# A change to a kernel

A Trainium2 kernel in raw Bass. Each change is traced through the code before it is run; then its result is given, and at the end why.

## The inputs

From the reference program:

~~~python
D_MODEL = 1024
BATCH = 1
SEQ = 256
DEPTH = 2
ATT_HEADS = 8
ATT_QK_DIM = 64
ATT_V_DIM = 2 * ATT_QK_DIM
ATT_QK_WIDTH = ATT_HEADS * 2 * ATT_QK_DIM
ATT_WIDTH = ATT_HEADS * ATT_V_DIM
Q_BLOCK = 128
ROPE_THETA = 10000.0
LAMBDA_STD = 0.1
CONV_WIDTH = D_MODEL
CONV_TAPS = 31
CONV_LN_EPS = 1e-5
RWKV_WIDTH = D_MODEL
RWKV_HEAD_DIM = 64
RWKV_HEADS = RWKV_WIDTH // RWKV_HEAD_DIM
DECAY_LORA = 64
AAA_LORA = 64
GATE_LORA = 128
RWKV_GN_EPS = 64e-5
ATT_IN = 2 * ATT_QK_WIDTH + ATT_WIDTH
CONV_IN = 2 * CONV_WIDTH
RWKV_IN = 3 * RWKV_WIDTH + DECAY_LORA + AAA_LORA + GATE_LORA
N_BRANCH = 3
GATE_IN = N_BRANCH * D_MODEL
C_IN = ATT_IN + CONV_IN + RWKV_IN + GATE_IN
PEER_HEADS = 8
PEER_TOPK = 16
N_KEYS = 128
N_EXPERTS = N_KEYS * N_KEYS
PEER_QUERY_DIM = 256
PEER_HALF = PEER_QUERY_DIM // 2
PEER_CHUNK = 128
NORM_EPS = 1e-6
MAX_POS_OFFSET = 4096
kernel_name = "hybrid_gated_diffattn_conformer_rwkv7_peer"
~~~

The reference program's inputs, by name, type and shape:

~~~text
x: float32 [1, 256, 1024]
c: float32 [1, 1024]
positions: int32 [1, 256]
w_ada: float32 [2, 1024, 6144]
b_ada: float32 [2, 6144]
norm1_g: float32 [2, 1024]
w_in: float32 [2, 1024, 11520]
lam_q1: float32 [2, 64]
lam_k1: float32 [2, 64]
lam_q2: float32 [2, 64]
lam_k2: float32 [2, 64]
att_head_g: float32 [2, 8, 128]
w_att_o: float32 [2, 1024, 1024]
conv_w: float32 [2, 31, 1024]
conv_b: float32 [2, 1024]
conv_ln_g: float32 [2, 1024]
conv_ln_b: float32 [2, 1024]
w_conv_o: float32 [2, 1024, 1024]
rwkv_mu: float32 [2, 3328]
rwkv_w0: float32 [2, 1024]
rwkv_w2: float32 [2, 64, 1024]
rwkv_a0: float32 [2, 1024]
rwkv_a2: float32 [2, 64, 1024]
rwkv_g2: float32 [2, 128, 1024]
rwkv_k_k: float32 [2, 1024]
rwkv_k_a: float32 [2, 1024]
rwkv_r_k: float32 [2, 16, 64]
rwkv_gn_g: float32 [2, 1024]
rwkv_gn_b: float32 [2, 1024]
w_rwkv_o: float32 [2, 1024, 1024]
w_out: float32 [2, 1024, 1024]
norm2_g: float32 [2, 1024]
peer_w_q: float32 [2, 1024, 2048]
peer_key1: float32 [2, 128, 128]
peer_key2: float32 [2, 128, 128]
peer_u: float32 [2, 16384, 1024]
peer_v: float32 [2, 16384, 1024]
final_g: float32 [1024]
~~~

## The kernel

This version passes the check below. Parts that the changes do not touch are left out, as marked.

~~~python
from contextlib import ExitStack
import concourse.bass as bass
from concourse import mybir
import numpy as np
P = 128
T = 256
D = 1024
KD = D // P
TT = T // P
DEPTH = 2
H = 8
RH = 16
HN = 64
TAPS = 31
KEYS = 128
EPS = 1e-6
LN_EPS = 1e-5
GN_EPS = 64e-5
DECAY = float(np.exp(-0.5))
N_ADA, N_Z, N_O = 6 * D // T, 45, 4
ADA = 0
Z = ADA + N_ADA
Z_CONV, Z_RWKV, Z_QK, Z_V, Z_GATE = Z, Z + 8, Z + 21, Z + 29, Z + 33
ATT_O = Z + N_Z
CONV_O = ATT_O + N_O
LORA = CONV_O + N_O
RWKV_O = LORA + 1
W_OUT = RWKV_O + N_O
W_Q = W_OUT + N_O
PEER = W_Q + H * 2 * P // T
CHUNKS = KEYS
BLOCKS = PEER + CHUNKS
SLOTS = 4
BLK = KD * T
PRM = {}
# ... lines 36 to 39 left out
    PRM[_name] = (_n, _n + _w)
    _n += _w
N_PRM = _n
CST = {}
# ... lines 44 to 48 left out
N_CST = _n
LEVELS = 7
GRP = 8
def constants():
    c = np.zeros((P, N_CST), np.float32)
    def put(name, a):
        c[:, CST[name][0]:CST[name][1]] = a
    i, j = np.arange(P)[:, None], np.arange(P)[None, :]
    put("ident", i == j)
    put("ones", 1.0)
    put("head_ones", i // HN == j // HN)
    strict, incl = (i < j), (i <= j)
    put("pair_mask", np.concatenate([strict, incl, strict, incl], 1))
    levels = [((i // (2 * b) == j // (2 * b)) & (i // b % 2 == 0) & (j // b % 2 == 1)) for b in (1, 2, 4, 8, 16, 32, 64)]
    put("merge_mask", np.concatenate(levels, 1))
    put("causal", np.concatenate([np.zeros((P, P)), np.where(j <= i, 0.0, -3.0e38)], 1))
    put("iota", j + 0 * i)
    put("scan_keep", (np.arange(T)[None, :] % P != 0) + 0 * i)
    put("inv_freq", (np.float32(10000.0) ** (-(np.arange(32, dtype=np.float32)) / 32))[np.arange(P) % 32][:, None])
    put("eps", np.array([[EPS, LN_EPS, GN_EPS]]) + 0 * i)
    return c
def two_pi_parts():
    parts, rest = [], 2.0 * np.pi
    for bits in (7, 11, 30):
        e = 2.0 ** (np.floor(np.log2(rest)) - bits)
        p = np.floor(rest / e) * e
        parts.append(float(p))
        rest -= p
    return parts
class Chain:
    def __init__(self, eng, sem):
        self.eng, self.sem, self.n = eng, sem, 0
    def join(self, ins):
        self.n += 1
        ins.then_inc(self.sem, 1)
        self.eng.wait_ge(self.sem, self.n)
def build(nc, stream, prm_dram, cst_dram, pos_dram, c_dram, fg_dram, x_dram, out_dram, dbg=None):
    F32, F32R, I32, U32 = mybir.dt.float32, mybir.dt.float32r, mybir.dt.int32, mybir.dt.uint32
    ACT, ALU = mybir.ActivationFunctionType, mybir.AluOpType
    X = mybir.AxisListType.X
    with ExitStack() as ctx:
        def sb(name, shape, dt=F32):
            return ctx.enter_context(nc.sbuf_tensor(name, shape, dt))
        def sem(name):
            return ctx.enter_context(nc.semaphore(name))
        region_at = -(-nc.sbuf_base // 32) * 32
        R = sb("region", [P, 32768])
        ring = sb("ring", [P, SLOTS, BLK])
        xT = sb("xT", [P, KD, T])
        hT = sb("hT", [P, KD, T])
        cst = sb("cst", [P, N_CST])
        prm = sb("prm", [P, N_PRM])
# ... lines 101 to 107 left out
        small = sb("small", [P, 256])
        route = sb("route", [P, 3, T])
        ps = ctx.enter_context(nc.psum_tensor("ps", [P, 8, 512], F32))
        def K(name):
            return cst[:, CST[name][0]:CST[name][1]]
        def V(name, i=None):
            a, b = PRM[name]
            return prm[:, a:b] if i is None else prm[:, a + i:a + i + 1]
        def view(off, *shape):
            n = int(np.prod(shape))
            ap = R[:, off:off + n]
            if len(shape) == 1:
                return ap
            names = "abcd"[:len(shape)]
            return ap.rearrange(f"p ({' '.join(names)}) -> p {' '.join(names)}", **{k: s for k, s in zip(names, shape)})
        ident, ones, head_ones = K("ident"), K("ones"), K("head_ones")
# ... lines 124 to 143 left out
        AR = view(23040, KD, TT, 2, P)
# ... lines 145 to 152 left out
        XY = view(18944, GRP, 2, P)
# ... lines 154 to 157 left out
        smid = view(32256, 4, HN)
        sqx = view(0, KD, T)
        q2 = view(0, 16, T)
        scs = view(4096, 16, KEYS)
        wk = view(6144, 16, KEYS)
        cand = view(8192, H, 16, 16)
        cwk = view(10240, H, 16, 16)
        eq = view(12288, P, 16)
        tv = view(14336, 16, 16)
        ti = view(14592, 16, 16)
        tif = view(14848, 16, 16)
        top = view(15104, H, 16)
        seli = view(15232, H, 16)
        ab = view(15360, 2, P)
        abf = view(15616, 2, P)
        i12 = view(15872, 3, P)
        C = [view(16384 * tt, KEYS, P) for tt in range(TT)]
        hot = sb("hot", [P, 2, 8, P])
        act_s = hot[:, 0, :, :].rearrange("p a c -> p (a c)").rearrange("p (n t) -> p n t", n=4)
        act_w = hot[:, 1, :, :].rearrange("p a c -> p (a c)").rearrange("p (n t) -> p n t", n=4)
        def peer(name, off, *shape, dt=F32R):
            return nc.alloc_sbuf_tensor_at(name, [P, *shape], dt, offset=region_at + 4 * off)
        h_hi, h_lo = peer("h_hi", 0, KD, T), peer("h_lo", 2048, KD, T)
        u_hi, u_lo = peer("u_hi", 4096, 2, D), peer("u_lo", 6144, 2, D)
        v_hi, v_lo = peer("v_hi", 8192, 4, D), peer("v_lo", 12288, 4, D)
        w_hi, w_lo = peer("w_hi", 16384, 2, T), peer("w_lo", 16896, 2, T)
        c_row = peer("c_row", 17408, 4, T, dt=F32)
        gates_dram = nc.dram_tensor("gate_rows", (KEYS, P, T), F32, kind="Internal").ap()
# ... lines 186 to 188 left out
        stag = sb("stag", [P, 3, 16])
        zero = sb("zero", [P, P])
        landed = [sem(f"block_landed{s}") for s in range(SLOTS)]
        used = sem("block_used")
        bank_read = [sem(f"bank_read{b}") for b in range(4)]
# ... lines 194 to 196 left out
        names = ("squares", "sumsq", "root", "h_ready", "ada_sum", "zraw_read", "glu_ready", "rope_added",
# ... lines 198 to 202 left out
                 "red_mm", "kk_root", "zeroed", "lam_sum", "lam_exp",
                 "att_squares", "conv_act", "lora_act", "gn_squares", "ln_squares", "bonus_prod", "rwkv_out", "merged_ready", "normed",
                 "ln_affine", "decay_sums", "decays", "centred", "top_shifted", "top_exp", "route_ready", "staged",
                 "c_silu", "row_hot", "pool_steps", "gates_stored", "u_hi", "u_lo", "v_hi", "w_raw", "w_hi", "w_split", "mixed", "h_split")
        S = {n: sem(n) for n in names}
        layer_done, layer_go, seen = sem("layer_done"), sem("layer_go"), sem("layer_seen")
        cst_in, first, stored, dbg_s = sem("cst_landed"), sem("first_steps"), sem("stored"), sem("dbg_s")
# ... lines 210 to 213 left out
        def gi(n):
            return n - Z if n < LORA else n - Z - 1
        def bank(n):
            return gi(n) % 4
        def bank_wait(eng, n):
            if gi(n) // 4:
                eng.wait_ge(bank_read[bank(n)], gi(n) // 4)
        def was_read(eng, n):
            eng.wait_ge(bank_read[bank(n)], gi(n) // 4 + 1)
        def pair(n):
            return ps[:, bank(n), :].rearrange("p (a t) -> p a t", a=2)
        def gate_blocks(u, place):
            if place == 0:
                return [Z_GATE + (u if u < 4 else 4 + 2 * (u - 4))]
            return [Z_GATE + 5 + 2 * (u - 4)] if u >= 4 else []
        class Stages:
            def __init__(self, eng):
                self.eng, self.k = eng, 0
            def meet(self):
                self.k += 1
                self.eng.drain().then_inc(stage, 1)
                self.eng.wait_ge(stage, 4 * self.k)
        def layer_end(eng, l, clears=False):
            if not clears:
                eng.drain().then_inc(layer_done, 1)
                eng.wait_ge(layer_go, l + 1)
                eng.sem_inc(seen, 1)
            else:
                eng.drain()
                eng.wait_ge(layer_done, l * 4 + 4)
                eng.sem_inc(seen, 1)
                for s in cleared:
                    eng.sem_clear(s)
                eng.sem_inc(layer_go, 1)
# ... lines 248 to 270 left out
        def _(pe):
            mm = nc.tensor.matmul
            def arrived(n):
                pe.wait_ge(landed[n % SLOTS], 16 * (n // SLOTS + 1))
            def project(n, src, token_major=False):
                arrived(n)
                bank_wait(pe, n)
                w, o = blk[n % SLOTS], pair(n)
                for a in range(2):
                    for k in range(KD):
                        if token_major:
                            ins = mm(o[:, a, :], src[:, k, a * P:(a + 1) * P], w[:, k, :], start=k == 0, stop=k == KD - 1)
                        else:
                            ins = mm(o[:, a, :], w[:, k, a * P:(a + 1) * P], src[:, k, :], start=k == 0, stop=k == KD - 1)
                ins.then_inc(used, 1)
            def norm_sum(count):
                pe.wait_ge(S["squares"], count)
                for k in range(KD):
                    ins = mm(ps[:, 4, 0:T], ones, sqx[:, k, :], start=k == 0, stop=k == KD - 1)
                ins.then_inc(S["sumsq"], 1)
            def head_sums(src, w):
                for k in range(KD):
                    ins = mm(ps[:, 4 + k // 2, (k % 2) * T:(k % 2 + 1) * T], w, src[:, k, :], start=True, stop=True)
                ins.then_inc(S["red_mm"], 1)
            def total_sum(src):
                for k in range(KD):
                    ins = mm(ps[:, 4, 0:T], ones, src[:, k, :], start=k == 0, stop=k == KD - 1)
                ins.then_inc(S["red_mm"], 1)
            pe.wait_ge(cst_in, 64)
            with pe.Fori(0, DEPTH) as l:
# ... lines 301 to 454 left out
                st.meet()
                norm_sum(2)
                pe.wait_ge(S["h_ready"], 2)
                for n in range(W_Q, PEER):
                    project(n, hT)
                st.meet()
                for tt in range(TT):
                    if tt:
                        pe.wait_ge(S["key_read"], 1)
                    for i in range(16):
                        kT = prm[:, PRM["keys"][0] + (i % 2) * KEYS:PRM["keys"][0] + (i % 2 + 1) * KEYS]
                        ins = mm(ps[:, 4 + i // 4, (i % 4) * P:(i % 4 + 1) * P], q2[:, i, tt * P:(tt + 1) * P], kT, start=True, stop=True)
                    ins.then_inc(S["key_mm"], 1)
                for tt in range(TT):
                    pe.wait_ge(S["route_ready"], tt + 1)
                    if tt:
                        pe.wait_ge(S["route_copied"], 1)
                    for i in range(3):
                        ins = nc.tensor.transpose(ps[:, 0, i * P:(i + 1) * P], i12[:, i, :], ident)
                    ins.then_inc(S["route_T"], 1)
                st.meet()
                with pe.Fori(0, T // 16) as g:
                    for q in range(4):
                        pe.wait_ge(S["hot_ready"], g * 4 + (q + 1))
                        pe.wait_ge(S["row_hot"], g * 4 + (q + 2))
                        pe.wait_ge(S["gates_copied"], g * 4 + (q + 1))
                        for t in range(4):
# ... lines 482 to 485 left out
                for b in range(4):
                    mm(ps[:, 4 + b, :], zero[:, :], K("pair_mask"), start=True, stop=False, skip_group_check=True)
                pe.wait_ge(S["h_split"], 1)
                def scores(c, g=0):
                    pe.wait_ge(S["u_lo"], 4 * g + (c + 1))
                    if c >= 4:
                        pe.wait_ge(S["s_gelu"], 4 * g + (c - 3))
                    for k in range(KD):
                        uh, ul = (u[:, c % 2, k * P:(k + 1) * P] for u in (u_hi, u_lo))
                        for i, (x, y) in enumerate(((uh, h_hi), (uh, h_lo), (ul, h_hi))):
                            ins = mm(ps[:, c % 4, 0:T], x, y[:, k, :], start=k == 0 and i == 0, stop=k == KD - 1 and i == 2)
                    ins.then_inc(S["s_ready"], 1)
                def mix(c, g=0):
                    pe.wait_ge(used, 4 * g + (PEER + c + 1))
                    pe.wait_ge(S["w_split"], 4 * g + (c + 1))
                    for k in range(KD):
                        vh, vl = (v[:, c % 4, k * P:(k + 1) * P] for v in (v_hi, v_lo))
                        for x, y in ((vh, w_hi), (vh, w_lo), (vl, w_hi)):
                            ins = mm(ps[:, 4 + k // 2, (k % 2) * T:(k % 2 + 1) * T], x, y[:, c % 2, :],
                                     start=False, stop=False, skip_group_check=True)
                    ins.then_inc(S["mixed"], 1)
# ... lines 507 to 524 left out
        def _(act):
            A = nc.scalar.activation
            def norm_root(count):
                A(sqx, xT[:, :, :], ACT.Square).then_inc(S["squares"], 1)
                act.wait_ge(S["sumsq"], count)
                A(rstd[:, :], ps[:, 4, 0:T], ACT.Sqrt, bias=eps[0], scale=1.0 / D).then_inc(S["root"], 1)
# ... lines 531 to 534 left out
            with act.Fori(0, DEPTH) as l:
# ... lines 536 to 560 left out
                def gate(n):
                    i = n - Z_GATE
                    act.wait_ge(used, n + 1)
                    A(gates[:, 2 * i:2 * i + 2, :], pair(n), ACT.Sigmoid).then_inc(bank_read[bank(n)], 1)
# ... lines 565 to 625 left out
                for g in range(4):
# ... lines 627 to 631 left out
                    for tt in range(TT):
                        e = g * TT + tt
                        act.wait_ge(S["rhs_mm"], e + 1)
                        A(rhs_u[:, 0:4, :], ps[:, 6, 0:T].rearrange("p (s i) -> p s i", s=4), ACT.Copy).then_inc(S["rhs_copied"], 1)
                        act.wait_ge(S["u_mm"], e + 1)
                        A(uu[:, 0:4, :], ps[:, 7, 0:T].rearrange("p (s i) -> p s i", s=4), ACT.Copy).then_inc(S["u_copied"], 1)
                        act.wait_ge(S["y_mm"], e + 1)
                        A(yT[:, 2 * g:2 * g + 2, tt * P:(tt + 1) * P], ps[:, 6, 0:T].rearrange("p (s q) -> p s q", s=2),
                          ACT.Copy).then_inc(S["y_copied"], 1)
                st.meet()
                act.wait_ge(S["centred"], 1)
# ... lines 643 to 645 left out
                    .then_inc(S["root"], 1)
                st.meet()
                norm_root(2)
                for i in range(8):
                    n = W_Q + i
                    act.wait_ge(used, n + 1)
                    A(q2[:, 2 * i:2 * i + 2, :], pair(n), ACT.Copy).then_inc(bank_read[bank(n)], 1)
                st.meet()
                for tt in range(TT):
                    act.wait_ge(S["key_mm"], tt + 1)
                    if tt:
                        act.wait_ge(S["route_ready"], 1)
                    A(scs, ps[:, 4:8, :].rearrange("p b (a t) -> p (b a) t", a=4), ACT.Copy).then_inc(S["key_read"], 1)
                    act.wait_ge(S["top_shifted"], tt + 1)
                    A(top, top, ACT.Exp).then_inc(S["top_exp"], 1)
                    act.wait_ge(S["route_T"], tt + 1)
                    A(route[:, :, tt * P:(tt + 1) * P], ps[:, 0, 0:3 * P].rearrange("p (i t) -> p i t", i=3), ACT.Copy)\
                        .then_inc(S["route_copied"], 1)
                st.meet()
                act.sem_inc(S["gates_copied"], 4)
                for tt in range(TT):
# ... lines 667 to 669 left out
                            A(C[tt][:, :, bass.ds(g * 16 + 4 * q, 4)], ps[:, q, :].rearrange("p (t i) -> p i t", t=4), ACT.Copy)\
                                .then_inc(S["gates_copied"], 1)
                    act.wait_ge(S["gates_copied"], 4 + P // 4 * (tt + 1))
                    act.dma_start(gates_dram[:, :, tt * P:(tt + 1) * P].rearrange("i p t -> p i t"), C[tt]).then_inc(S["gates_stored"], 16)
                act.wait_ge(S["gates_stored"], 32)
                st.meet()
                for c in range(2):
                    act.dma_start(c_row[:, c, :], gates_dram[c]).then_inc(row_in[c], 16)
                def split_hi(c, which, g=0):
                    slot = (PEER + c) % SLOTS
                    if which == "u":
                        act.wait_ge(landed[slot], 16 * g + 16 * ((PEER + c) // SLOTS + 1))
                        if c >= 2:
                            act.wait_ge(S["s_ready"], 4 * g + (c - 1))
                        A(u_hi[:, c % 2, :], ring[:, slot, 0:D], ACT.Copy).then_inc(S["u_hi"], 1)
                    else:
                        if c >= 4:
                            act.wait_ge(S["mixed"], 4 * g + (c - 3))
                        A(v_hi[:, c % 4, :], ring[:, slot, D:], ACT.Copy).then_inc(S["v_hi"], 1)
                def gelu(c, g=0, more=True):
                    if c >= 2:
                        act.wait_ge(S["w_split"], 4 * g + (c - 1))
                    if more:
                        i = (c + 2) % 4
                        act.dma_start(c_row[:, i, :], gates_dram[4 * g + (c + 2)]).then_inc(row_in[i], 16)
                    act.wait_ge(S["s_ready"], 4 * g + (c + 1))
                    A(act_s[:, c % 4, :], ps[:, c % 4, 0:T], ACT.Gelu).then_inc(S["s_gelu"], 1)
                def act_step(i, g=0):
                    if i + 1 >= 0:
                        gelu(i + 1, g, more=i + 3 < CHUNKS)
                    if i + 3 < CHUNKS:
                        split_hi(i + 3, "u", g)
                    if 0 <= i + 2 < CHUNKS:
                        split_hi(i + 2, "v", g)
                for i in range(-3, 2):
                    act_step(i)
                with act.Fori(0, CHUNKS // 4 - 2) as g:
                    for i in range(2, 6):
                        act_step(i, g)
                for i in range(CHUNKS - 6, CHUNKS - 1):
# ... lines 710 to 714 left out
        def _(dve):
            vec = nc.vector
            def modulate(which, shift, count, gains=None):
                dve.wait_ge(S["root"], count)
                ch.join(vec.reciprocal(rstd[:, :], rstd[:, :]))
                for k in range(KD):
                    g1 = gs[:, which, k:k + 1] if gains is None else gains[:, k:k + 1]
                    ins = vec.scalar_tensor_tensor(hT[:, k, :], xT[:, k, :], g1, rstd[:, :], ALU.mult, ALU.mult)
                if shift is None:
                    ins.then_inc(S["normed"], 1)
                    return
                ch.join(ins)
                for k in range(KD):
                    ins = vec.tensor_scalar(hT[:, k, :], hT[:, k, :], ada[:, shift + k:shift + k + 1], None, ALU.add)
                ins.then_inc(S["h_ready"], 1)
# ... lines 730 to 750 left out
            with dve.Fori(0, DEPTH) as l:
# ... lines 752 to 782 left out
                def taps(a, b):
                    for tap in range(a, b):
                        for k in range(KD):
                            if tap == 0:
                                ins = vec.tensor_scalar(cy[:, k, :], upad[:, k, 0:T], V("conv_w", k), V("conv_b", k), ALU.mult, ALU.add)
                            else:
                                ins = vec.scalar_tensor_tensor(cy[:, k, :], upad[:, k, tap:tap + T], V("conv_w", tap * KD + k),
                                                               cy[:, k, :], ALU.mult, ALU.add)
                        ch.join(ins)
# ... lines 792 to 966 left out
                for i in range(4):
                    n = RWKV_O + i
                    t = sg[:, 2 * i:2 * i + 2, :]
                    dve.wait_ge(used, n + 1)
                    vec.tensor_tensor(t, pair(n), gates[:, 16 + 2 * i:18 + 2 * i, :], ALU.mult).then_inc(bank_read[bank(n)], 1)
                    was_read(dve, n)
                    ins = vec.tensor_tensor(merged[:, 2 * i:2 * i + 2, :], merged[:, 2 * i:2 * i + 2, :], t, ALU.add)
                ins.then_inc(S["merged_ready"], 1)
                for i in range(4):
                    n = W_OUT + i
                    dve.wait_ge(used, n + 1)
                    for a in range(2):
                        k = 2 * i + a
                        ins = vec.scalar_tensor_tensor(xT[:, k, :], pair(n)[:, a, :], gate1[:, 0, k:k + 1], xT[:, k, :], ALU.mult, ALU.add)
                    ins.then_inc(bank_read[bank(n)], 1)
                st.meet()
                modulate(1, 24, 4)
                st.meet()
                for tt in range(TT):
                    dve.wait_ge(S["key_read"], tt + 1)
                    for i in range(16):
                        ins = vec.max(tv[:, i, 0:8], scs[:, i, :])
                    ch.join(ins)
                    tiu = ti.bitcast(U32)
                    for i in range(16):
                        vec.max_index(tiu[:, i, 0:8], tv[:, i, 0:8], scs[:, i, :])
                        ins = vec.match_replace(wk[:, i, :], tv[:, i, 0:8], scs[:, i, :], -3.0e38)
                    ch.join(ins)
                    for i in range(16):
                        ins = vec.max(tv[:, i, 8:16], wk[:, i, :])
                    ch.join(ins)
                    for i in range(16):
                        ins = vec.max_index(tiu[:, i, 8:16], tv[:, i, 8:16], wk[:, i, :])
                    ch.join(ins)
                    tvh = tv.rearrange("p (h c) k -> p h c k", c=2)
                    ch.join(vec.tensor_copy(tif, tiu))
                    for h in range(H):
                        ins = vec.tensor_tensor(cand[:, h, :, :], tvh[:, h, 0, :].rearrange("p (a o) -> p a o", o=1).broadcast_to([P, 16, 16]),
                                                tvh[:, h, 1, :].rearrange("p (o a) -> p o a", o=1).broadcast_to([P, 16, 16]), ALU.add)
                    ch.join(ins)
                    cf = cand.rearrange("p h a b -> p h (a b)")
                    wf = cwk.rearrange("p h a b -> p h (a b)")
                    selu = seli.bitcast(U32)
                    for h in range(H):
                        ins = vec.max(top[:, h, 0:8], cf[:, h, :])
                    ch.join(ins)
                    for h in range(H):
                        vec.max_index(selu[:, h, 0:8], top[:, h, 0:8], cf[:, h, :])
                        ins = vec.match_replace(wf[:, h, :], top[:, h, 0:8], cf[:, h, :], -3.0e38)
                    ch.join(ins)
                    for h in range(H):
                        ins = vec.max(top[:, h, 8:16], wf[:, h, :])
                    ch.join(ins)
                    for h in range(H):
                        ins = vec.max_index(selu[:, h, 8:16], top[:, h, 8:16], wf[:, h, :])
                    ch.join(ins)
                    ch.join(vec.tensor_copy(small[:, 40:48], top[:, :, 0]))
                    vec.tensor_tensor(top, top, small[:, 40:48].rearrange("p (h o) -> p h o", o=1).broadcast_to([P, H, 16]), ALU.subtract)\
                        .then_inc(S["top_shifted"], 1)
                    abu, sf = ab.bitcast(U32), selu.rearrange("p h k -> p (h k)")
                    vec.tensor_scalar(abu[:, 0, :], sf, 4, None, ALU.logical_shift_right)
                    ch.join(vec.tensor_scalar(abu[:, 1, :], sf, 15, None, ALU.bitwise_and))
                    ch.join(vec.tensor_copy(abf, abu))
                    if tt:
                        dve.wait_ge(S["route_T"], 1)
                    tih = tif.rearrange("p (h c) k -> p h c k", c=2)
                    for c in range(2):
                        io = K("iota")[:, 0:16].rearrange("p (o k) -> p o k", o=1).broadcast_to([P, P, 16])
                        ch.join(vec.tensor_tensor(eq, io, abf[:, c, :].rearrange("p (k o) -> p k o", o=1).broadcast_to([P, P, 16]), ALU.is_equal))
                        for h in range(H):
                            e8 = eq[:, 16 * h:16 * h + 16, :]
                            ins = vec.tensor_tensor(e8, e8, tih[:, h, c, :].rearrange("p (o k) -> p o k", o=1).broadcast_to([P, 16, 16]), ALU.mult)
                        ch.join(ins)
                        ch.join(vec.tensor_reduce(i12[:, c, :], eq, X, ALU.add))
                    dve.wait_ge(S["top_exp"], tt + 1)
                    ch.join(vec.tensor_reduce(small[:, 48:56], top, X, ALU.add))
                    ch.join(vec.reciprocal(small[:, 48:56], small[:, 48:56]))
                    vec.tensor_tensor(i12[:, 2, :].rearrange("p (h k) -> p h k", h=H), top,
                                      small[:, 48:56].rearrange("p (h o) -> p h o", o=1).broadcast_to([P, H, 16]), ALU.mult)\
                        .then_inc(S["route_ready"], 1)
                    dve.wait_ge(S["route_ready"], tt + 1)
                st.meet()
                with dve.Fori(0, T // 16) as g:
                    dve.wait_ge(S["row_hot"], g * 4 + 1)
                    vec.tensor_copy(stag[:, :, :], route[:, :, bass.ds(g * 16, 16)]).then_inc(S["staged"], 1)
                    dve.wait_ge(S["staged"], g + 1)
                    for q in range(4):
                        dve.wait_ge(S["gates_copied"], g * 4 + (q + 3))
                        for t in range(4):
                            u = 4 * q + t
                            s = u % 8
                            ins = vec.tensor_scalar(hot[:, 0, s, :], K("iota"), stag[:, 0, u:u + 1], stag[:, 2, u:u + 1],
                                                    ALU.is_equal, ALU.mult)
                        ins.then_inc(S["hot_ready"], 1)
                    dve.wait_ge(S["hot_ready"], g * 4 + 4)
                st.meet()
                ch.join(vec.tensor_copy(h_hi[:, :, :], hT[:, :, :]))
                vec.tensor_tensor(h_lo[:, :, :], hT[:, :, :], h_hi[:, :, :].bitcast(F32), ALU.subtract).then_inc(S["h_split"], 1)
                def split_lo(c, which, g=0):
                    slot = (PEER + c) % SLOTS
                    if which == "u":
                        dve.wait_ge(S["u_hi"], 4 * g + (c + 1))
                        vec.tensor_tensor(u_lo[:, c % 2, :], ring[:, slot, 0:D], u_hi[:, c % 2, :].bitcast(F32), ALU.subtract)\
                            .then_inc(S["u_lo"], 1)
                    else:
                        dve.wait_ge(S["v_hi"], 4 * g + (c + 1))
                        vec.tensor_tensor(v_lo[:, c % 4, :], ring[:, slot, D:], v_hi[:, c % 4, :].bitcast(F32), ALU.subtract)\
                            .then_inc(used, 1)
                def weigh(c, g=0):
                    dve.wait_ge(row_in[c % 4], 16 * g + 16 * (c // 4 + 1))
                    dve.wait_ge(S["s_gelu"], 4 * g + (c + 1))
                    w = act_w[:, c % 2, :]
                    vec.tensor_tensor(w, act_s[:, c % 4, :], c_row[:, c % 4, :], ALU.mult).then_inc(S["w_raw"], 1)
                    if c >= 2:
                        dve.wait_ge(S["mixed"], 4 * g + (c - 1))
                    dve.wait_ge(S["w_raw"], 4 * g + (c + 1))
                    vec.tensor_copy(w_hi[:, c % 2, :], w).then_inc(S["w_hi"], 1)
                    dve.wait_ge(S["w_hi"], 4 * g + (c + 1))
                    vec.tensor_tensor(w_lo[:, c % 2, :], w, w_hi[:, c % 2, :].bitcast(F32), ALU.subtract).then_inc(S["w_split"], 1)
                def dve_step(i, g=0):
                    if i + 1 >= 0:
                        weigh(i + 1, g)
                    if i + 3 < CHUNKS:
                        split_lo(i + 3, "u", g)
                    if 0 <= i + 2 < CHUNKS:
                        split_lo(i + 2, "v", g)
# ... lines 1093 to 1109 left out
        def _(pool):
            gp = nc.gpsimd
            with pool.Fori(0, DEPTH) as l:
# ... lines 1113 to 1123 left out
                for g in range(4):
                    pool.wait_ge(S["pairs_masked"], (g + 1) * GRP)
                    for lev in range(LEVELS):
                        lm = K("merge_mask")[:, lev * P:(lev + 1) * P].rearrange("p (o q) -> p o q", o=1).broadcast_to([P, 4, P])
                        for half in range(2):
# ... lines 1129 to 1132 left out
                                pool.wait_ge(S["dxy_added"], e - 1)
                            hs = slice(half * 4, half * 4 + 4)
                            gp.tensor_tensor(Ct[:, hs, :], Gm[:, hs, 0, :], lm, ALU.mult).then_inc(S["ct_ready"], 1)
                for _ in range(4):
                    st.meet()
                pool.sem_inc(S["row_hot"], 1)
                with pool.Fori(0, T // 16) as g:
                    for q in range(4):
# ... lines 1141 to 1143 left out
                        pool.sem_inc(S["pool_steps"], 1)
                        for t in range(4):
                            u = 4 * q + t
                            ins = gp.tensor_scalar(hot[:, 1, u % 8, :], K("iota"), stag[:, 1, u:u + 1], None, ALU.is_equal)
                        ins.then_inc(S["row_hot"], 1)
                for _ in range(2):
                    st.meet()
                layer_end(pool, l, clears=True)
def lay_out(inputs):
    f = lambda n: np.asarray(inputs[n])
    L = DEPTH
    stream = np.empty((L * BLOCKS, P, BLK), np.float32)
    def tiles(w):
        n = w.shape[1] // T
        return w.reshape(KD, P, n, T).transpose(2, 1, 0, 3).reshape(n, P, BLK)
# ... lines 1159 to 1170 left out
    prm = np.zeros((L, P, N_PRM), np.float32)
# ... lines 1172 to 1184 left out
        def put(name, a):
            prm[l, :, PRM[name][0]:PRM[name][1]] = a
# ... lines 1187 to 1206 left out
def kernel(**inputs):
    import concourse.bacc as _bacc
    from concourse.bass_utils import run_bass_kernel_spmd as _run
    nc = _bacc.Bacc("TRN2", target_bir_lowering=False, num_devices=1)
    arrays = lay_out(inputs)
    args = [nc.dram_tensor(f"in_{n}", a.shape, mybir.dt.from_np(a.dtype), kind="ExternalInput").ap() for n, a in arrays.items()]
    out = nc.dram_tensor("out", (P, KD, T), mybir.dt.float32, kind="ExternalOutput").ap()
    build(nc, *args, out)
    r = _run(nc, [{f"in_{n}": a for n, a in arrays.items()}], core_ids=[0])
    return np.ascontiguousarray(r.results[0]["out"].transpose(2, 1, 0).reshape(1, T, D))
~~~

## The check

Each version is built for the chip and then run in the instruction-level simulator with its race detector on. The run must end, and the outputs must be finite and agree with the reference within bounds. A version can fail by a data race, a semaphore race, a deadlock, NaN or inf, wrong values, a read of memory that it has not written, or a refusal by the build. The simulator fills memory that was never written with NaN and refuses most reads of bytes that still belong to an earlier tile.

## Change 1, to the kernel above

~~~diff
--- before.py
+++ after.py
@@ -49,6 +49,8 @@
 N_CST = _n
 LEVELS = 7
 GRP = 8
+EARLY = 16
+VEC_ROWS = ((0,), (0, 1))
 def constants():
     c = np.zeros((P, N_CST), np.float32)
     def put(name, a):
@@ -158,19 +160,19 @@
         smid = view(32256, 4, HN)
         sqx = view(0, KD, T)
         q2 = view(0, 16, T)
-        scs = view(4096, 16, KEYS)
-        wk = view(6144, 16, KEYS)
-        cand = view(8192, H, 16, 16)
-        cwk = view(10240, H, 16, 16)
-        eq = view(12288, P, 16)
-        tv = view(14336, 16, 16)
-        ti = view(14592, 16, 16)
-        tif = view(14848, 16, 16)
-        top = view(15104, H, 16)
-        seli = view(15232, H, 16)
-        ab = view(15360, 2, P)
-        abf = view(15616, 2, P)
-        i12 = view(15872, 3, P)
+        scs = view(4096, H, 4, KEYS)
+        wk = view(8192, 4, KEYS)
+        cand = view(8704, TT, 16, 16)
+        cwk = view(9216, TT, 16, 16)
+        tv = view(9728, 2 * TT * H, 16)
+        ti = view(10240, 2 * TT * H, 16)
+        tif = view(10752, 2 * TT * H, 16)
+        top = view(11264, TT * H, 16)
+        seli = view(11520, TT * H, 16)
+        ab = view(11776, 2, T)
+        abf = view(12288, 2, T)
+        i12 = view(12800, TT, 3, P)
+        eq = view(16384, 2, T, 16)
         C = [view(16384 * tt, KEYS, P) for tt in range(TT)]
         hot = sb("hot", [P, 2, 8, P])
         act_s = hot[:, 0, :, :].rearrange("p a c -> p (a c)").rearrange("p (n t) -> p n t", n=4)
@@ -203,7 +205,7 @@
                  "red_mm", "kk_root", "zeroed", "lam_sum", "lam_exp",
                  "att_squares", "conv_act", "lora_act", "gn_squares", "ln_squares", "bonus_prod", "rwkv_out", "merged_ready", "normed",
                  "ln_affine", "decay_sums", "decays", "centred", "top_shifted", "top_exp", "route_ready", "staged",
-                 "c_silu", "row_hot", "pool_steps", "gates_stored", "u_hi", "u_lo", "v_hi", "w_raw", "w_hi", "w_split", "mixed", "h_split")
+                 "c_silu", "row_hot", "pool_steps", "gates_stored", "first_stored", "u_hi", "u_lo", "v_hi", "w_raw", "w_hi", "w_split", "mixed", "h_split")
         S = {n: sem(n) for n in names}
         layer_done, layer_go, seen = sem("layer_done"), sem("layer_go"), sem("layer_seen")
         cst_in, first, stored, dbg_s = sem("cst_landed"), sem("first_steps"), sem("stored"), sem("dbg_s")
@@ -455,23 +457,26 @@
                 st.meet()
                 norm_sum(2)
                 pe.wait_ge(S["h_ready"], 2)
-                for n in range(W_Q, PEER):
-                    project(n, hT)
-                st.meet()
+                def key_scores(h):
+                    was_read(pe, W_Q + h)
+                    if h >= 4:
+                        pe.wait_ge(S["key_read"], h - 3)
+                    for tt in range(TT):
+                        for c in range(2):
+                            kT = prm[:, PRM["keys"][0] + c * KEYS:PRM["keys"][0] + (c + 1) * KEYS]
+                            ins = mm(ps[:, 4 + h % 4, (2 * tt + c) * P:(2 * tt + c + 1) * P], q2[:, 2 * h + c, tt * P:(tt + 1) * P], kT,
+                                     start=True, stop=True)
+                    ins.then_inc(S["key_mm"], 1)
+                for h in range(H):
+                    project(W_Q + h, hT)
+                    if h:
+                        key_scores(h - 1)
+                key_scores(H - 1)
+                pe.wait_ge(S["route_ready"], 1)
                 for tt in range(TT):
-                    if tt:
-                        pe.wait_ge(S["key_read"], 1)
-                    for i in range(16):
-                        kT = prm[:, PRM["keys"][0] + (i % 2) * KEYS:PRM["keys"][0] + (i % 2 + 1) * KEYS]
-                        ins = mm(ps[:, 4 + i // 4, (i % 4) * P:(i % 4 + 1) * P], q2[:, i, tt * P:(tt + 1) * P], kT, start=True, stop=True)
-                    ins.then_inc(S["key_mm"], 1)
-                for tt in range(TT):
-                    pe.wait_ge(S["route_ready"], tt + 1)
-                    if tt:
-                        pe.wait_ge(S["route_copied"], 1)
-                    for i in range(3):
-                        ins = nc.tensor.transpose(ps[:, 0, i * P:(i + 1) * P], i12[:, i, :], ident)
-                    ins.then_inc(S["route_T"], 1)
+                    for j in range(3):
+                        ins = nc.tensor.transpose(ps[:, tt, j * P:(j + 1) * P], i12[:, tt, j, :], ident)
+                ins.then_inc(S["route_T"], 1)
                 st.meet()
                 with pe.Fori(0, T // 16) as g:
                     for q in range(4):
@@ -646,21 +651,19 @@
                     .then_inc(S["root"], 1)
                 st.meet()
                 norm_root(2)
-                for i in range(8):
-                    n = W_Q + i
-                    act.wait_ge(used, n + 1)
-                    A(q2[:, 2 * i:2 * i + 2, :], pair(n), ACT.Copy).then_inc(bank_read[bank(n)], 1)
-                st.meet()
-                for tt in range(TT):
-                    act.wait_ge(S["key_mm"], tt + 1)
-                    if tt:
-                        act.wait_ge(S["route_ready"], 1)
-                    A(scs, ps[:, 4:8, :].rearrange("p b (a t) -> p (b a) t", a=4), ACT.Copy).then_inc(S["key_read"], 1)
-                    act.wait_ge(S["top_shifted"], tt + 1)
-                    A(top, top, ACT.Exp).then_inc(S["top_exp"], 1)
-                    act.wait_ge(S["route_T"], tt + 1)
-                    A(route[:, :, tt * P:(tt + 1) * P], ps[:, 0, 0:3 * P].rearrange("p (i t) -> p i t", i=3), ACT.Copy)\
-                        .then_inc(S["route_copied"], 1)
+                for h in range(H + 1):
+                    if h < H:
+                        n = W_Q + h
+                        act.wait_ge(used, n + 1)
+                        A(q2[:, 2 * h:2 * h + 2, :], pair(n), ACT.Copy).then_inc(bank_read[bank(n)], 1)
+                    if h:
+                        act.wait_ge(S["key_mm"], h)
+                        A(scs[:, h - 1, :, :], ps[:, 4 + (h - 1) % 4, :].rearrange("p (a t) -> p a t", a=4), ACT.Copy).then_inc(S["key_read"], 1)
+                act.wait_ge(S["top_shifted"], 1)
+                A(top, top, ACT.Exp).then_inc(S["top_exp"], 1)
+                act.wait_ge(S["route_T"], 1)
+                A(route.rearrange("p i (a t) -> p a i t", a=2), ps[:, 0:2, 0:3 * P].rearrange("p a (i t) -> p a i t", i=3), ACT.Copy)\
+                    .then_inc(S["route_copied"], 1)
                 st.meet()
                 act.sem_inc(S["gates_copied"], 4)
                 for tt in range(TT):
@@ -670,8 +673,14 @@
                             A(C[tt][:, :, bass.ds(g * 16 + 4 * q, 4)], ps[:, q, :].rearrange("p (t i) -> p i t", t=4), ACT.Copy)\
                                 .then_inc(S["gates_copied"], 1)
                     act.wait_ge(S["gates_copied"], 4 + P // 4 * (tt + 1))
-                    act.dma_start(gates_dram[:, :, tt * P:(tt + 1) * P].rearrange("i p t -> p i t"), C[tt]).then_inc(S["gates_stored"], 16)
-                act.wait_ge(S["gates_stored"], 32)
+                    to = gates_dram[:, :, tt * P:(tt + 1) * P].rearrange("i p t -> p i t")
+                    if tt == 0:
+                        act.dma_start(to, C[0]).then_inc(S["gates_stored"], 16)
+                    else:
+                        act.dma_start(to[:, :EARLY], C[1][:, :EARLY]).then_inc(S["first_stored"], 16)
+                        act.dma_start(to[:, EARLY:], C[1][:, EARLY:]).then_inc(S["gates_stored"], 16)
+                act.wait_ge(S["gates_stored"], 16)
+                act.wait_ge(S["first_stored"], 16)
                 st.meet()
                 for c in range(2):
                     act.dma_start(c_row[:, c, :], gates_dram[c]).then_inc(row_in[c], 16)
@@ -703,6 +712,7 @@
                         split_hi(i + 2, "v", g)
                 for i in range(-3, 2):
                     act_step(i)
+                act.wait_ge(S["gates_stored"], 32)
                 with act.Fori(0, CHUNKS // 4 - 2) as g:
                     for i in range(2, 6):
                         act_step(i, g)
@@ -981,70 +991,70 @@
                     ins.then_inc(bank_read[bank(n)], 1)
                 st.meet()
                 modulate(1, 24, 4)
-                st.meet()
-                for tt in range(TT):
-                    dve.wait_ge(S["key_read"], tt + 1)
-                    for i in range(16):
-                        ins = vec.max(tv[:, i, 0:8], scs[:, i, :])
+                tiu, selu = ti.bitcast(U32), seli.bitcast(U32)
+                for h in range(H):
+                    dve.wait_ge(S["key_read"], h + 1)
+                    four = [(tt, c, tt * 16 + 2 * h + c, scs[:, h, 2 * tt + c, :]) for tt in range(TT) for c in range(2)]
+                    for tt, c, i, x in four:
+                        ins = vec.max(tv[:, i, 0:8], x)
                     ch.join(ins)
-                    tiu = ti.bitcast(U32)
-                    for i in range(16):
-                        vec.max_index(tiu[:, i, 0:8], tv[:, i, 0:8], scs[:, i, :])
-                        ins = vec.match_replace(wk[:, i, :], tv[:, i, 0:8], scs[:, i, :], -3.0e38)
+                    for tt, c, i, x in four:
+                        vec.max_index(tiu[:, i, 0:8], tv[:, i, 0:8], x)
+                        ins = vec.match_replace(wk[:, 2 * tt + c, :], tv[:, i, 0:8], x, -3.0e38)
                     ch.join(ins)
-                    for i in range(16):
-                        ins = vec.max(tv[:, i, 8:16], wk[:, i, :])
+                    for tt, c, i, x in four:
+                        ins = vec.max(tv[:, i, 8:16], wk[:, 2 * tt + c, :])
                     ch.join(ins)
-                    for i in range(16):
-                        ins = vec.max_index(tiu[:, i, 8:16], tv[:, i, 8:16], wk[:, i, :])
+                    for tt, c, i, x in four:
+                        vec.max_index(tiu[:, i, 8:16], tv[:, i, 8:16], wk[:, 2 * tt + c, :])
+                    for tt in range(TT):
+                        i = tt * 16 + 2 * h
+                        ins = vec.tensor_tensor(cand[:, tt, :, :], tv[:, i, :].rearrange("p (a o) -> p a o", o=1).broadcast_to([P, 16, 16]),
+                                                tv[:, i + 1, :].rearrange("p (o a) -> p o a", o=1).broadcast_to([P, 16, 16]), ALU.add)
                     ch.join(ins)
-                    tvh = tv.rearrange("p (h c) k -> p h c k", c=2)
-                    ch.join(vec.tensor_copy(tif, tiu))
-                    for h in range(H):
-                        ins = vec.tensor_tensor(cand[:, h, :, :], tvh[:, h, 0, :].rearrange("p (a o) -> p a o", o=1).broadcast_to([P, 16, 16]),
-                                                tvh[:, h, 1, :].rearrange("p (o a) -> p o a", o=1).broadcast_to([P, 16, 16]), ALU.add)
+                    cf, wf = (a.rearrange("p t a b -> p t (a b)") for a in (cand, cwk))
+                    for tt in range(TT):
+                        ins = vec.max(top[:, tt * H + h, 0:8], cf[:, tt, :])
                     ch.join(ins)
-                    cf = cand.rearrange("p h a b -> p h (a b)")
-                    wf = cwk.rearrange("p h a b -> p h (a b)")
-                    selu = seli.bitcast(U32)
-                    for h in range(H):
-                        ins = vec.max(top[:, h, 0:8], cf[:, h, :])
+                    for tt in range(TT):
+                        m = tt * H + h
+                        vec.max_index(selu[:, m, 0:8], top[:, m, 0:8], cf[:, tt, :])
+                        ins = vec.match_replace(wf[:, tt, :], top[:, m, 0:8], cf[:, tt, :], -3.0e38)
                     ch.join(ins)
-                    for h in range(H):
-                        vec.max_index(selu[:, h, 0:8], top[:, h, 0:8], cf[:, h, :])
-                        ins = vec.match_replace(wf[:, h, :], top[:, h, 0:8], cf[:, h, :], -3.0e38)
+                    for tt in range(TT):
+                        ins = vec.max(top[:, tt * H + h, 8:16], wf[:, tt, :])
                     ch.join(ins)
-                    for h in range(H):
-                        ins = vec.max(top[:, h, 8:16], wf[:, h, :])
+                    for tt in range(TT):
+                        m = tt * H + h
+                        ins = vec.max_index(selu[:, m, 8:16], top[:, m, 8:16], wf[:, tt, :])
                     ch.join(ins)
-                    for h in range(H):
-                        ins = vec.max_index(selu[:, h, 8:16], top[:, h, 8:16], wf[:, h, :])
-                    ch.join(ins)
-                    ch.join(vec.tensor_copy(small[:, 40:48], top[:, :, 0]))
-                    vec.tensor_tensor(top, top, small[:, 40:48].rearrange("p (h o) -> p h o", o=1).broadcast_to([P, H, 16]), ALU.subtract)\
-                        .then_inc(S["top_shifted"], 1)
-                    abu, sf = ab.bitcast(U32), selu.rearrange("p h k -> p (h k)")
-                    vec.tensor_scalar(abu[:, 0, :], sf, 4, None, ALU.logical_shift_right)
-                    ch.join(vec.tensor_scalar(abu[:, 1, :], sf, 15, None, ALU.bitwise_and))
-                    ch.join(vec.tensor_copy(abf, abu))
-                    if tt:
-                        dve.wait_ge(S["route_T"], 1)
-                    tih = tif.rearrange("p (h c) k -> p h c k", c=2)
-                    for c in range(2):
-                        io = K("iota")[:, 0:16].rearrange("p (o k) -> p o k", o=1).broadcast_to([P, P, 16])
-                        ch.join(vec.tensor_tensor(eq, io, abf[:, c, :].rearrange("p (k o) -> p k o", o=1).broadcast_to([P, P, 16]), ALU.is_equal))
-                        for h in range(H):
-                            e8 = eq[:, 16 * h:16 * h + 16, :]
-                            ins = vec.tensor_tensor(e8, e8, tih[:, h, c, :].rearrange("p (o k) -> p o k", o=1).broadcast_to([P, 16, 16]), ALU.mult)
-                        ch.join(ins)
-                        ch.join(vec.tensor_reduce(i12[:, c, :], eq, X, ALU.add))
-                    dve.wait_ge(S["top_exp"], tt + 1)
-                    ch.join(vec.tensor_reduce(small[:, 48:56], top, X, ALU.add))
-                    ch.join(vec.reciprocal(small[:, 48:56], small[:, 48:56]))
-                    vec.tensor_tensor(i12[:, 2, :].rearrange("p (h k) -> p h k", h=H), top,
-                                      small[:, 48:56].rearrange("p (h o) -> p h o", o=1).broadcast_to([P, H, 16]), ALU.mult)\
-                        .then_inc(S["route_ready"], 1)
-                    dve.wait_ge(S["route_ready"], tt + 1)
+                def by_group(a):
+                    return a.rearrange("p (m o) -> p m o", o=1).broadcast_to([P, TT * H, 16])
+                ch.join(vec.tensor_copy(small[:, 40:56], top[:, :, 0]))
+                vec.tensor_tensor(top, top, by_group(small[:, 40:56]), ALU.subtract).then_inc(S["top_shifted"], 1)
+                abu, sf = ab.bitcast(U32), selu.rearrange("p m k -> p (m k)")
+                vec.tensor_copy(tif, tiu)
+                vec.tensor_scalar(abu[:, 0, :], sf, 4, None, ALU.logical_shift_right)
+                ch.join(vec.tensor_scalar(abu[:, 1, :], sf, 15, None, ALU.bitwise_and))
+                ch.join(vec.tensor_copy(abf, abu))
+                tih = tif.rearrange("p (m c) k -> p m c k", c=2)
+                io = K("iota")[:, 0:16].rearrange("p (o k) -> p o k", o=1).broadcast_to([P, T, 16])
+                for c in range(2):
+                    ins = vec.tensor_tensor(eq[:, c], io, abf[:, c, :].rearrange("p (k o) -> p k o", o=1).broadcast_to([P, T, 16]), ALU.is_equal)
+                ch.join(ins)
+                for c in range(2):
+                    e4 = eq[:, c].rearrange("p (m k) j -> p m k j", k=16)
+                    key = tih[:, :, c, :].rearrange("p m (o k) -> p m o k", o=1).broadcast_to([P, TT * H, 16, 16])
+                    ins = vec.tensor_tensor(e4, e4, key, ALU.mult)
+                ch.join(ins)
+                for c in range(2):
+                    for tt in range(TT):
+                        ins = vec.tensor_reduce(i12[:, tt, c, :], eq[:, c, tt * P:(tt + 1) * P, :], X, ALU.add)
+                dve.wait_ge(S["top_exp"], 1)
+                ch.join(vec.tensor_reduce(small[:, 56:72], top, X, ALU.add))
+                ch.join(vec.reciprocal(small[:, 56:72], small[:, 56:72]))
+                vec.tensor_tensor(i12[:, :, 2, :].rearrange("p t (h k) -> p t h k", h=H), top.rearrange("p (t h) k -> p t h k", t=TT),
+                                  by_group(small[:, 56:72]).rearrange("p (t h) k -> p t h k", t=TT), ALU.mult).then_inc(S["route_ready"], 1)
                 st.meet()
                 with dve.Fori(0, T // 16) as g:
                     dve.wait_ge(S["row_hot"], g * 4 + 1)
@@ -1054,14 +1064,16 @@
                         dve.wait_ge(S["gates_copied"], g * 4 + (q + 3))
                         for t in range(4):
                             u = 4 * q + t
-                            s = u % 8
-                            ins = vec.tensor_scalar(hot[:, 0, s, :], K("iota"), stag[:, 0, u:u + 1], stag[:, 2, u:u + 1],
+                            if t in VEC_ROWS[q % 2]:
+                                vec.tensor_scalar(hot[:, 1, u % 8, :], K("iota"), stag[:, 1, u:u + 1], None, ALU.is_equal)
+                            ins = vec.tensor_scalar(hot[:, 0, u % 8, :], K("iota"), stag[:, 0, u:u + 1], stag[:, 2, u:u + 1],
                                                     ALU.is_equal, ALU.mult)
                         ins.then_inc(S["hot_ready"], 1)
                     dve.wait_ge(S["hot_ready"], g * 4 + 4)
-                st.meet()
+                dve.wait_ge(S["gates_stored"], 16)
                 ch.join(vec.tensor_copy(h_hi[:, :, :], hT[:, :, :]))
                 vec.tensor_tensor(h_lo[:, :, :], hT[:, :, :], h_hi[:, :, :].bitcast(F32), ALU.subtract).then_inc(S["h_split"], 1)
+                st.meet()
                 def split_lo(c, which, g=0):
                     slot = (PEER + c) % SLOTS
                     if which == "u":
@@ -1133,7 +1145,7 @@
                                 pool.wait_ge(S["dxy_added"], e - 1)
                             hs = slice(half * 4, half * 4 + 4)
                             gp.tensor_tensor(Ct[:, hs, :], Gm[:, hs, 0, :], lm, ALU.mult).then_inc(S["ct_ready"], 1)
-                for _ in range(4):
+                for _ in range(3):
                     st.meet()
                 pool.sem_inc(S["row_hot"], 1)
                 with pool.Fori(0, T // 16) as g:
@@ -1144,7 +1156,8 @@
                         pool.sem_inc(S["pool_steps"], 1)
                         for t in range(4):
                             u = 4 * q + t
-                            ins = gp.tensor_scalar(hot[:, 1, u % 8, :], K("iota"), stag[:, 1, u:u + 1], None, ALU.is_equal)
+                            if t not in VEC_ROWS[q % 2]:
+                                ins = gp.tensor_scalar(hot[:, 1, u % 8, :], K("iota"), stag[:, 1, u:u + 1], None, ALU.is_equal)
                         ins.then_inc(S["row_hot"], 1)
                 for _ in range(2):
                     st.meet()
~~~

### Trace

1. Hunks in order.
 - Constants: `EARLY = 16`, `VEC_ROWS`.
 - Views: routing scratch is repacked at R offsets 4096 to 13568, with `eq` at 16384 to 24576.
 - Names: a new semaphore `first_stored`.
 - PE: `key_scores(h)` interleaved with projections (banks 4 to 7); six transposes into banks 0 and 1; one meet removed.
 - ACT routing: q2 and `scs` copies interleaved, one `Exp`, one `route` copy, one meet removed.
 - ACT stores: C[0] on `gates_stored`; C[1] split over `first_stored` and `gates_stored`; waits of 16, 16 and a later 32.
 - DVE: top-k per head, both token tiles batched, one meet removed; some `hot[:, 1]` rows added; `h_hi`/`h_lo` moved before a meet behind `gates_stored` 16.
 - Pool: meets 4 to 3; some rows skipped.

2. Views in floats: q2 0–4096, scs 4096–8192, wk –8704, cand –9216, cwk –9728, tv –10240, ti –10752, tif –11264, top –11520, seli –11776, ab –12288, abf –12800, i12 12800–13568, eq 16384–24576. Nothing overlaps, and all stays within 32768. C[0] and C[1] cover this area, but are written only after the next meet.

3. Meets. PE, ACT and DVE each lose the one between projection and routing, and Pool goes from 4 to 3. The `4 * self.k` counts stay aligned. DVE still meets once after the gate loop, only later in its stream.

4. Could `key_scores` overwrite a bank in use? Head 0 takes bank 4, which `norm_sum(2)` used. `was_read(pe, W_Q)` needs ACT's q2 copy, queued behind the `Sqrt` that reads bank 4; ACT is strict FIFO per the Trainium skill's PSUM page, and `h_ready` already descends from `root`. Head 4 reuses bank 4 and waits `key_read` 1; head 7 waits 4, the read of head 3. Each is the right count.

5. Could that pipeline deadlock? PE runs project 0, project 1, scores 0, project 2, scores 1. ACT copies q2 pair 0, pair 1, then waits `key_mm` 1, which scores 0 raises once pair 0 is read. A middle trip: project 4 needs the read of project 0; scores 4 needs `key_read` 1, which ACT gave at h=1. The tail: `key_scores(7)` needs pair 7, copied before ACT waits `key_mm` 7, already raised. ACT then meets `key_mm` 8. No cycle.

6. Top-k on DVE. For h=0, `scs[:, 0, 2*tt+c, :]` matches the PSUM columns `(2 * tt + c) * P`. tv slot `tt*16+2h+c` gives pairs i, i+1. Each write-to-read step (max, replace, second max, cand, top) passes a `ch.join`. wk and cand reuse at h=1 follows several joins. The last head ends with a join before `small[:, 40:56]` is made.

7. Index expansion. `selu` flattens to tt*128+16h+k, and `tih` has m = tt*8+h, c, k. `eq * key` broadcasts over the slot dimension and keeps j last, so the reduce picks the right key. Operands have at most three free dimensions. The four i12 reduces precede two joins and the `route_ready` increment. PE waits 1, then transposes into banks 0 and 1, whose last q2 reads are ordered through `key_read`. The `route` copy has shape [P,2,3,128] on both sides.

8. Split one-hot rows. Even q: DVE does t=0, Pool t=1..3. Odd q: DVE t=0,1, Pool t=2,3. Pool's t=3 always sets `ins`. PE waits both `hot_ready` and `row_hot`. Reuse at step s: DVE waits `gates_copied` s+3, and with the initial 4 this means s−1 real copies, so step s−2, the same half of `hot`, is consumed. `stag` rewriting waits `row_hot` 4g+1 and DVE's own `hot_ready` 4g+4. Pool's own waits (1141–1143) are left out; they are unchanged.

9. C[1] split. C[1] keys from 16 on start at 16384 + 16·128 = 18432. `w_hi`, `w_lo` and `c_row` end at 17408 + 4·256 = 18432. So the part still being stored is not overwritten. Loads before the wait for 32: act_step up to i=1 calls `gelu(2)`, loading row 4, below 16. Space and rows fit.

10. Who can satisfy `gates_stored` >= 16? ACT does `act.dma_start(to, C[0]).then_inc(S["gates_stored"], 16)`, then builds tile 1, then `act.dma_start(to[:, EARLY:], C[1][:, EARLY:]).then_inc(S["gates_stored"], 16)`. No line between them waits for the first transfer. ACT's waits follow both issues: `act.wait_ge(S["gates_stored"], 16)`, then `first_stored` 16. Two transfers are outstanding on one semaphore, and 16 is half their total of 32. Before the change the only wait was 32, which neither transfer alone could meet.

11. Does the queue order close this? Both are on ACT's HWDGE. The Trainium skill's DMA page states completion is not FIFO per issuing engine, and that two DMAs in flight sharing one semaphore can pass a lower threshold on mixed increments. `first_stored` is raised only by the store of C[1]'s first 16 keys, and DVE does not wait for it before its writes. Tile 1's PE and ACT work takes time, but orders nothing against a DMA.

12. Does DVE close it by waiting earlier? DVE's `dve.wait_ge(S["gates_stored"], 16)` follows its last `hot_ready` wait of 64. ACT needs nothing from DVE after that, so the late store may be issued before, during or after that wait. Its increments can therefore meet DVE's wait too.

13. What hangs on it: `h_hi` and `h_lo` write floats 0–4096, which C[0]'s store reads. These writes rest on that ambiguous 16. The writes would be a data race too, but the wait itself comes first.

14. `first_stored` clearing: the list `cleared` is left out (210–213), so no verdict rests on it. The later wait of 32 on ACT is sound, since it takes both full increments.

15. Weighing: the rest of the routing rewrite traces clean. The fault is the wait for 16 on `gates_stored` while two 16-increment stores are unordered, present on every schedule as a missing order whatever the timing. The forecast is a semaphore race in the first layer's gate stage; the overwrite of C[0]'s bytes is the consequence. Residual doubt is whether the detector treats two stores from one queue as completing in order.

Verdict before the run: it fails with a semaphore race (chance of passing: 15 in 100).

### Result

The version failed with a semaphore race.

~~~text
SemaphoreRace: Activation (I-3924) increments semaphore 190:gates_stored from 16 to 32 and is not ordered after DVE (I-5630)'s wait for it >= 16, which can be met by Activation (I-3870) (incremented it to 16) and also by this update: on hardware the wait may pass after either.
~~~

## Trying a fix

Steps 10 and 12 of the trace found this: I-3870 is the C[0] store, I-3924 the late C[1] store that takes 190:gates_stored from 16 to 32, and I-5630 DVE's wait for 16. ACT's printed wait for 16 has the same slip. A repair must keep the late increment off the semaphore of both waits.

~~~diff
--- before.py
+++ after.py
@@ -676,10 +676,9 @@
                     to = gates_dram[:, :, tt * P:(tt + 1) * P].rearrange("i p t -> p i t")
                     if tt == 0:
-                        act.dma_start(to, C[0]).then_inc(S["gates_stored"], 16)
+                        act.dma_start(to, C[0]).then_inc(S["first_stored"], 16)
                     else:
                         act.dma_start(to[:, :EARLY], C[1][:, :EARLY]).then_inc(S["first_stored"], 16)
                         act.dma_start(to[:, EARLY:], C[1][:, EARLY:]).then_inc(S["gates_stored"], 16)
-                act.wait_ge(S["gates_stored"], 16)
-                act.wait_ge(S["first_stored"], 16)
+                act.wait_ge(S["first_stored"], 32)
                 st.meet()
                 for c in range(2):
@@ -713,5 +712,5 @@
                 for i in range(-3, 2):
                     act_step(i)
-                act.wait_ge(S["gates_stored"], 32)
+                act.wait_ge(S["gates_stored"], 16)
                 with act.Fori(0, CHUNKS // 4 - 2) as g:
                     for i in range(2, 6):
@@ -1071,5 +1070,5 @@
                         ins.then_inc(S["hot_ready"], 1)
                     dve.wait_ge(S["hot_ready"], g * 4 + 4)
-                dve.wait_ge(S["gates_stored"], 16)
+                dve.wait_ge(S["first_stored"], 32)
                 ch.join(vec.tensor_copy(h_hi[:, :, :], hT[:, :, :]))
                 vec.tensor_tensor(h_lo[:, :, :], hT[:, :, :], h_hi[:, :, :].bitcast(F32), ALU.subtract).then_inc(S["h_split"], 1)
~~~

Both early waits now take 32 on first_stored, the whole of C[0] and the first 16 keys of C[1]; the late store alone raises gates_stored to 16. No wait can pass on a partial mixture. DVE waits for one more store, but ACT issues it without needing DVE, so no cycle arises. The remaining risks are the left-out clearing list, which likely takes in first_stored, and a fault elsewhere in the routing rewrite that the first message hid. Chance of passing: 84 in 100.

The patched version passed the check.

The run confirms that the message is gone and no other fault shows; the patched version was not run on a chip. The patch cures the fault, but orders DVE more than needed: the writes of `h_hi` and `h_lo` fall only on bytes of C[0], yet now wait for C[1]'s first keys too, so the split's overlap with that store is given up. "Must keep" is too strong: a wait for C[0]'s 16 before the late issue would also order it.

## Why change 1 failed

The rule is that an increment which a wait did not count, but by which it can also be met, must be ordered after the wait, or after the increments that it counted; the late store was ordered after neither. Before the change, `act.wait_ge(S["gates_stored"], 32)` needed both full increments, and DVE's split came after the next meet.

A chip could be harmed. The Trainium skill's DMA page says each engine that a DMA uses adds 1, so a later DMA's increments can fill the count before C[0] has landed.

The trace in hindsight. The forecast before the first run was right. Steps 10 and 12 decided it, and both hold. Recounted, 15*4+4 = 64 for the last `hot_ready` wait, and 16384+16*128 = 17408+4*256 = 18432 for the edge of the early keys. Step 8's Pool reuse rests partly on left-out lines; step 14 says so for `cleared`. The result settles step 15's doubt: issue from one queue is not taken as completion order. The overwrite in step 13 shares this cause and was not reported by itself; in the patched version DVE's wait for 32 on `first_stored` takes in the whole C[0] store.

To carry over. When a wait takes only part of what a semaphore will reach, check that each increment it does not count is ordered after the wait or after the increments it counts. Where DMAs in flight together share the semaphore, a wait for part of their total cannot tell which has landed; a wait for their full total can.
